# A change to a kernel

A Trainium2 kernel in raw Bass. Each change is traced through the code before it is run; then its result is given, and at the end why.

## The inputs

From the reference program:

~~~python
D_MODEL = 2048
BATCH = 1
SEQ = 256
DEPTH = 1
CTX_LEN = 256
GRID_W = 64
EPS = 1e-6
N_MOD = 6
D_MIX = D_MODEL
HY_W = D_MIX // 2
HY_GROUPS = 8
HY_ORDER = 2
HY_PROJ = (HY_ORDER + 1) * HY_W
HY_CONV = 3
HY_POS_EMB = 33
HY_FILT_H = 64
HY_TARGET = 1e-2
HY_FAST = 0.3
HY_SLOW = 1.5
SSD_W = D_MIX - HY_W
SSD_HEADDIM = 64
SSD_HEADS = SSD_W // SSD_HEADDIM
SSD_GROUPS = 2
SSD_HPG = SSD_HEADS // SSD_GROUPS
SSD_STATE = 128
SSD_CONV = 3
SSD_CHUNK = 128
SSD_XBC = SSD_W + 2 * SSD_GROUPS * SSD_STATE
SSD_DT = 2 * SSD_HEADS
PROJ_W = HY_PROJ + SSD_XBC + SSD_DT + SSD_W
D_FF = 4 * D_MODEL
CHUNK = 64
D_MIX_2 = D_MODEL
D_CONV = D_MIX_2 // 2
D_SSM = D_MIX_2 - D_CONV
CONV_WIDTH = 31
SSM_GROUP = 16
SSM_GROUPS = D_SSM // SSM_GROUP
SSM_STATE = 64
N_MEM = 256
MEM_HEADS = 4
MEM_HEAD_DIM = D_MODEL // MEM_HEADS
PEER_HEADS = 8
PEER_KEYS = 128
PEER_EXPERTS = PEER_KEYS * PEER_KEYS
PEER_DKEY = 128
PEER_HALF = PEER_DKEY // 2
PEER_TOPK = 16
PEER_BLOCK = 128
F32 = jnp.float32
def setup_inputs(seed=0):
    out = dict(first_inputs(seed))
    for name, value in second_inputs(seed + 1).items():
        if name != "x":
            out[name + "_2"] = value
    return out
def setup_inputs(seed=0):
    import zlib
    import numpy as np
    out = dict(_drawn_inputs(seed))
    spreads = {}
    factors = {'ctx': 4.897,
     'c_ctx': 5.324,
     'hy_conv_b': 2.906,
     'hy_norm_w': 3.822,
     'ssd_conv_b': 5.938,
     'ssd_d': 5.463,
     'ssd_norm_w': 3.812,
     'conv_ln_b_2': 4.011,
     'ssm_lam_re_2': 64.0,
     'norm_mem_g_2': 8.0,
     'mem_norm_g_2': 6.605,
     'norm_ffn_g_2': 8.0,
     'peer_w_q_2': 3.109,
     'peer_keys_2': 3.09,
     'peer_u_2': 3.458,
     'peer_v_2': 3.113}
    for name, (base, spread) in spreads.items():
        noise = np.random.default_rng([zlib.crc32(name.encode()), seed]).standard_normal(out[name].shape)
        drawn = base * np.exp(spread * noise) if base else spread * noise
        out[name] = jnp.asarray(drawn.astype(out[name].dtype))
    for name, factor in factors.items():
        out[name] = (out[name] * factor).astype(out[name].dtype)
    return out
~~~

## The kernel

This version passes the check below. Parts that the changes do not touch are left out, as marked.

~~~python
import math
from contextlib import ExitStack
import numpy as np
import concourse.bass as bass
from concourse import mybir
F32 = mybir.dt.float32
F32R = mybir.dt.float32r
U32 = mybir.dt.uint32
ALU = mybir.AluOpType
ACT = mybir.ActivationFunctionType
AX_X = mybir.AxisListType.X
P = 128
T = 256
TT = T // P
D = 2048
KD = D // P
EPS = 1e-6
RING = 4
HALF = 8
SLOTS = 4
QUARTER = 4
NORM_BANK = 7
BANK = 512
HY = 1024
HT = HY // P
HY_TILES = 3 * HT
XBC_TILES = 12
Z_TILES = 8
GRID = 64
HEADS = 16
HEAD = 64
# ... lines 32 to 36 left out
PEER_HEADS = 8
KEYS = 128
TOPK = 16
TWO_PI = 6.283185
PARAM_COLS = dict(
    cond=2 * KD, b_ada=6 * KD, norm1=KD, hy_conv_w=3 * HY_TILES, hy_conv_b=HY_TILES,
    hy_bias=2 * HT, hy_norm=HT, ssd_conv_w=3 * XBC_TILES, ssd_conv_b=XBC_TILES, ssd_d=HT,
    ssd_norm=HT, norm2=KD, final1=KD, norm_mix=KD, conv_b=HT, ln_g=HT, ln_b=HT, grp_conv=HT,
    grp_ssm=HT, norm_mem=KD, mem_norm=KD, norm_ffn=KD, final2=KD, ssm_d=HT, lam_re=PAIRS,
    lam_im=PAIRS, log_dt=PAIRS, dt_bias=2 * HEADS, a_log=2 * HEADS, conv_w=CONV31 * HT,
    filt=4,
)
PARAM_AT, N_PARAM = {}, 0
# ... lines 50 to 56 stand in the diff
    N_CONST += _n
def spread(ap, axis, n):
    v = ap.unsqueeze(axis)
    shape = list(v.shape)
    shape[axis] = n
    return v.broadcast_to(shape)
class Signal:
    def __init__(self, sem):
        self.sem, self.base = sem, 0
class Chain:
    def __init__(self, sem):
        self.sem, self.n, self.per, self.i = sem, 0, 0, None
    def step(self, eng, ins):
        ins.then_inc(self.sem, 1)
        self.n += 1
        eng.wait_ge(self.sem, self.n if self.i is None else self.i * self.per + self.n)
# ... lines 73 to 79 left out
class Core:
    def __init__(self, nc, ctx, dram):
        self.nc, self.dram, self.ctx = nc, dram, ctx
        self.sb = lambda name, shape, dt=F32: ctx.enter_context(nc.sbuf_tensor(name, shape, dt))
        self.ring = self.sb("ring", [P, RING, HALF, P])
        self.hi = self.sb("weights_hi", [P, SLOTS, QUARTER, P], F32R)
        self.lo = self.sb("weights_lo", [P, SLOTS, QUARTER, P], F32R)
        self.params = self.sb("params", [P, N_PARAM])
        self.consts = self.sb("consts", [P, N_CONST])
        self.ones = self.sb("ones", [P, P])
        self.small = self.sb("small", [P, 4])
        self.mod = self.sb("mod", [P, 6 * KD, 2])
        self.gain = self.sb("gain", [P, 3 * KD])
        self.x = self.sb("x", [P, KD, T])
        self.ps = ctx.enter_context(nc.psum_tensor("ps", [P, 8, BANK], F32))
        self.landed = [self.sem(f"weights_landed{s}") for s in range(RING)]
        self.rounded, self.split, self.multiplied = (self.sem(f"weights_{n}") for n in ("rounded", "split", "multiplied"))
        self.moved, self.summed, self.shaped = (self.sem(f"tile_{n}") for n in ("moved", "summed", "shaped"))
        self.source_rounded, self.source_split = self.sem("source_rounded"), self.sem("source_split")
        self.quarters, self.tiles, self.moves, self.shapes, self.sources = 0, 0, 0, 0, 0
        self.begun = False
        self.norm_signals = [Signal(self.sem(f"norm_{n}")) for n in ("squared", "summed", "rooted", "scaled")]
        self.hyena_signals = {n: self.sem(f"hyena_{n}") for n in ("turned", "token", "spectrum", "product", "result")}
        self.dve = Chain(self.sem("vector_step"))
        self.act = Chain(self.sem("scalar_step"))
        self.pool = Chain(self.sem("gpsimd_step"))
        self.prm = {n: self.params[:, PARAM_AT[n]:PARAM_AT[n] + c] for n, c in PARAM_COLS.items()}
        self.cst = {n: self.consts[:, CONST_AT[n]:CONST_AT[n] + c] for n, c in CONST_COLS.items()}
        self.squares = self.consts[:, CONST_AT["tri_f"]:CONST_AT["tri_f"] + T]
    def sem(self, name):
# ... lines 110 to 122 stand in the diff
            sp.dma_start(core.ring[:, s], core.block(next_w[0], next_w[1] + s)).then_inc(core.landed[s], 16)
def make_hi(core, act, g, i, per, base):
    slot, at = g // 2 % RING, g % 2 * QUARTER
    if g % 2 == 0:
        act.wait_ge(core.landed[slot], i * (2 * per) + 16 * (base // 8 + g // 8 + 1))
    act.wait_ge(core.multiplied, i * per + (base + g + 1))
    act.activation(core.hi[:, g % SLOTS], core.ring[:, slot, at:at + QUARTER], ACT.Copy).then_inc(core.rounded, 1)
def make_lo(core, dve, g, i, per, base):
    slot, at = g // 2 % RING, g % 2 * QUARTER
    dve.wait_ge(core.rounded, i * per + (base + g + 1))
    dve.tensor_tensor(core.lo[:, g % SLOTS], core.ring[:, slot, at:at + QUARTER],
                      core.hi[:, g % SLOTS].bitcast(F32), ALU.subtract).then_inc(core.split, 1)
def begin(core, eng, make, per, base, begun, source=None, quarters=SLOTS):
    for g in range(SLOTS):
        if source is not None and g < quarters:
# ... lines 138 to 144 stand in the diff
            for g in range(s * quarters + SLOTS, (s + 1) * quarters + SLOTS):
                if g < per or not last:
                    make(core, eng, g, i, per, base)
# ... lines 148 to 154 stand in the diff
def first_of_next(core, eng, make, base):
    return lambda g: make(core, eng, g, 0, 2 * SLOTS, base)
def add_squares(core, dve, n, scratch):
    x = core.x[:, n, :]
    core.dve.step(dve, dve.tensor_tensor(scratch, x, x, ALU.mult))
    core.dve.step(dve, dve.tensor_tensor(core.squares, core.squares, scratch, ALU.add))
def rms_stage(core, name, src, dst, tiles, gain, bias=None, squares=None, sum_result=False, store=None):
    nc, ps = core.nc, core.ps
    squared, summed, rooted, scaled = core.norm_signals
    own_squares = squares is None
    with ExitStack() as own:
# ... lines 166 to 169 left out
        group = tiles // 4
        with nc.Block() as block:
            @block.scalar
            def _(act):
                def squares_of(tensor, g):
# ... lines 175 to 205 left out
            def _(sp):
                if store is not None:
                    stored = core.sem("result_stored")
                    for g in range(4):
                        sp.wait_ge(scaled.sem, scaled.base + (g + 1) * group)
                        at = slice(g * group, (g + 1) * group)
                        sp.dma_start(store[:, at, :], dst[:, at, :]).then_inc(stored, 16)
                    sp.wait_ge(stored, 64)
            @block.vector
            def _(dve):
                dve.wait_ge(rooted.sem, rooted.base + 1)
                core.dve.step(dve, dve.reciprocal(rstd[:], std[:]))
                for t in range(tiles):
                    dve.scalar_tensor_tensor(dst[:, t, :], src[:, t, :], gain[:, t:t + 1], rstd[:],
# ... lines 220 to 255 stand in the diff
            pool.dma_start(core.x[:], dram["x"]).then_inc(tables, 16)
            pool.dma_start(ctx_tile[:], dram["ctx"]).then_inc(tables, 16)
            for tile, name in const_loads:
                pool.dma_start(tile, dram[name]).then_inc(tables, 16)
            pool.wait_ge(tables, 16 * (3 + len(const_loads)))
            for j, src in enumerate((core.x, ctx_tile)):
                sum_tiles(core, pool, src[:], scratch[:, 0:KD, :], squares[:, j:j + 1, :])
        @block.vector
# ... lines 264 to 318 stand in the diff
    with nc.Block() as block:
        @block.scalar
        def _(act):
            for t in range(0, tiles, group):
                act.activation(dst[:, t:t + group, 0, :], src[:, t:t + group, :], ACT.Copy).then_inc(core.shaped, 1)
        @block.vector
        def _(dve):
            for t in range(0, tiles, group):
                dve.wait_ge(core.shaped, base + t // group + 1)
# ... lines 328 to 330 left out
class Norm:
    def __init__(self, src, gain, bias=None, squares=None):
        self.src, self.gain, self.bias, self.squares = src, gain, bias, squares
class Layer:
    def __init__(self, w, tiles, rhs, into=None, shape=None, finish=None, first=0, quarters=4, source=None, steps=0,
                 squares=False, norm=None):
        self.squares, self.norm = squares, norm
        self.w, self.tiles, self.rhs, self.into, self.shape, self.finish = w, tiles, rhs, into, shape, finish
        self.first, self.quarters, self.source, self.steps = first, quarters, source, steps
        self.unroll = 2 * SLOTS // quarters
        self.rounds, self.per = tiles // self.unroll, 2 * SLOTS
def sum_tiles(core, pool, src, scratch, out):
    step = lambda ins: core.pool.step(pool, ins)
    step(pool.tensor_tensor(scratch, src, src, ALU.mult))
    half = KD // 2
    while half:
# ... lines 347 to 360 stand in the diff
        core.moves += layer.tiles
        core.shapes += layer.tiles if layer.shape is not None else 0
        core.sources += layer.quarters if layer.source is not None else 0
    with ExitStack() as own:
        width = max([len(layer.rhs) for layer in layers if layer.into is None], default=0)
        sums = own.enter_context(nc.sbuf_tensor(f"{name}_sums", [P, 2, width, T], F32)) if width else None
        if norm is not None:
            std, rstd = (own.enter_context(nc.sbuf_tensor(f"{name}_{n}", [P, T], F32)) for n in ("std", "rstd"))
        block = own.enter_context(nc.Block())
# ... lines 370 to 373 left out
        def run(eng, make, source_of, take_of):
            starts = [source_of(layer) for layer in layers]
            begin(core, eng, make, layers[0].per, layers[0].Q, begun, starts[0], layers[0].quarters)
            for layer, after, start in zip(layers, layers[1:] + [None], starts[1:] + [None]):
                def follow(g):
                    if start is not None and g < after.quarters:
                        start(eng, g)
                    make(core, eng, g, 0, after.per, after.Q)
# ... lines 382 to 397 stand in the diff
        def _(pool):
            if squares_of is not None:
                pool.wait_ge(loaded, 16 * len(loads))
                sum_tiles(core, pool, loads[0][0], *squares_of)
        @block.scalar
        def _(act):
            if norm is not None:
                total = ps[:, 1, 0:T]
                if norm.squares is not None:
                    total = ps[:, NORM_BANK, 0:T]
                    act.wait_ge(summed.sem, summed.base + 1)
                act.activation(std[:], total, ACT.Sqrt, bias=core.small[:, EPS_COL:EPS_COL + 1],
                               scale=1.0 / D).then_inc(rooted.sem, 1)
            def source_of(layer):
                def source(act, q):
# ... lines 413 to 422 left out
                    act.activation(layer.rhs[0][:, at, 0, :], layer.source[:, at, :], ACT.Copy).then_inc(core.source_rounded, 1)
                return source if layer.source is not None else None
            def take_of(layer):
                def take(act, n, i, s):
                    act.wait_ge(core.multiplied, i * layer.per + (layer.Q + SLOTS + (s + 1) * layer.quarters))
                    for j, slot in enumerate(slots(layer, n, s)):
                        ins = act.activation(slot, ps[:, s % 2 + 2 * j, T:2 * T], ACT.Copy)
                    ins.then_inc(core.moved, 1)
# ... lines 431 to 436 stand in the diff
        def _(dve):
            if norm is not None:
                dve.wait_ge(rooted.sem, rooted.base + 1)
                core.dve.step(dve, dve.reciprocal(rstd[:], std[:]))
# ... lines 441 to 464 left out
            def take_of(layer):
                chained = core.dve.n
                def take(dve, n, i, s):
                    if s == 0 and layer.steps:
                        core.dve.loop(i, layer.steps * layer.unroll, chained)
                    dve.wait_ge(core.moved, i * layer.unroll + (layer.M + s + 1))
                    for j, slot in enumerate(slots(layer, n, s)):
                        ins = dve.tensor_tensor(slot, slot, ps[:, s % 2 + 2 * j, 0:T], ALU.add)
                    ins.then_inc(core.summed, 1)
                    if layer.shape is not None:
                        dve.wait_ge(core.shaped, i * layer.unroll + (layer.S + s + 1))
                    elif layer.finish is not None:
                        dve.wait_ge(core.summed, i * layer.unroll + (layer.N + s + 3))
                    if layer.finish is not None:
# ... lines 479 to 484 stand in the diff
                pe.wait_ge(core.source_split, layer.A + q + 1)
            pe.wait_ge(core.split, i * layer.per + (layer.Q + g + 1))
            for k in range(QUARTER):
                at, last = q * QUARTER + k, (q, k) == (layer.quarters - 1, QUARTER - 1)
                for part in ((core.lo, core.hi) if last else (core.hi, core.lo)):
                    for j, r in enumerate(layer.rhs):
                        if part is core.hi:
                            out, moving = ps[:, s % 2 + 2 * j, :], r[:, at].rearrange("p a t -> p (a t)")
                        else:
                            out, moving = ps[:, s % 2 + 2 * j, 0:T], r[:, at, 0, :]
                        mm = pe.matmul(out, part[:, g % SLOTS, k, :], moving,
                                       start=at == 0 and part is core.hi, stop=last and part is core.hi)
            mm.then_inc(core.multiplied, 1)
        @block.tensor
# ... lines 499 to 510 stand in the diff
        rooted.base += 1
        scaled.base += KD
def conv3_layer(core, w, tiles, rhs, first, dests, taps, bias, rows, source=None, norm=None):
    def centre(act, n, slots):
# ... lines 515 to 519 left out
        for dst, slot, g in zip(dests, slots, rows):
# ... lines 521 to 527 left out
    return Layer(w, tiles, rhs, shape=centre, finish=neighbours, first=first * 2, source=source, steps=len(rhs),
                 norm=norm)
def dt_stage(core, wdt, h_parts, ctx_parts, ssd, xbc, xbc_ctx):
    nc, ps = core.nc, core.ps
# ... lines 532 to 534 left out
    with ExitStack() as own:
        sb = lambda name: own.enter_context(nc.sbuf_tensor(f"dt_{name}", [P, 4, H2], F32))
        v, e, u, lnu, zero, den, rest = (sb(n) for n in ("v", "e", "u", "lnu", "zero", "den", "rest"))
# ... lines 538 to 540 left out
        rows = own.enter_context(nc.sbuf_tensor("dt_rows", [2 * H2, 2, 2, T], F32))
# ... lines 542 to 583 left out
                dve.tensor_tensor(w[:, :, 1, :], wdt[:], w[:, :, 0, :].bitcast(F32), ALU.subtract).then_inc(s["split"], 1)
                for j in range(2):
                    dve.wait_ge(s["products"], j + 1)
                    dve.tensor_copy(rows[:, j], ps[0:2 * H2, 3 + j, :].rearrange("p (a t) -> p a t", a=2)).then_inc(s["rows"], 1)
# ... lines 588 to 614 left out
    step = lambda ins: core.dve.step(dve, ins)
# ... lines 616 to 623 left out
    nc, ps, dram = core.nc, core.ps, core.dram
# ... lines 625 to 628 left out
        sb = lambda name, shape: own.enter_context(nc.sbuf_tensor(f"filt_{name}", shape, F32))
        fw1, fw2, hdn = sb("w1", [33, 64]), sb("w2", [64, 64]), sb("hdn", [64, T])
        fw3, window = sb("w3", [64, 2, HY]), sb("window", [P, TT, HY])
        tmp, norm = sb("tmp", [P, 4, BANK]), sb("norm", [P, HY])
# ... lines 633 to 731 left out
    nc, ps = core.nc, core.ps
    per = {"turned": 4, "token": 4, "spectrum": 2, "product": 12, "result": 2}
    s = core.hyena_signals
    after = {n: o * c for n, c in per.items()}
    spectrum = lambda c: 4 - 4 * c
    with ExitStack() as own:
        sb = lambda name, shape: own.enter_context(nc.sbuf_tensor(f"hy{o}_{name}", shape, F32))
# ... lines 739 to 801 left out
def ssd_state_stage(core, ssd, xbc, xbc_ctx):
    nc, ps = core.nc, core.ps
    F, B = 0, 1
    s = {n: core.sem(f"state_{n}") for n in ("turned", "token", "xdt", "weighted", "sum", "taken")}
# ... lines 806 to 809 left out
        sb = lambda name, shape: own.enter_context(nc.sbuf_tensor(f"st_{name}", shape, F32))
# ... lines 811 to 852 left out
                def take(j):
                    q, d = jobs[j]
                    dve.wait_ge(s["sum"], j + 1)
                    sums = ps[:, 4 + 2 * (j % 2):6 + 2 * (j % 2), :].rearrange("p g (h e) -> p (g h) e", e=HEAD)
                    etot = lambda q, d: spread(ssd.etot[:, q, heads(d)], 2, HEAD)
                    first = {F: 0, B: 1}[d]
                    dst = ssd.state[:, d, first if q >= 2 else 1 - first]
                    if j in (0, 2):
                        ins = dve.tensor_tensor(dst, sums, etot(5 - q, d), ALU.mult)
                    elif j in (1, 3):
                        ins = dve.tensor_tensor(dst, dst, sums, ALU.add)
                    else:
                        step(dve.tensor_tensor(dst, ssd.state[:, d, first], etot(q, d), ALU.mult))
                        ins = dve.tensor_tensor(dst, dst, sums, ALU.add)
                    ins.then_inc(s["taken"], 1)
                    dve.wait_ge(s["taken"], j + 1)
# ... lines 869 to 882 left out
    nc, ps = core.nc, core.ps
# ... lines 884 to 886 left out
        sb = lambda name, shape: own.enter_context(nc.sbuf_tensor(f"scan_{name}", shape, F32))
# ... lines 888 to 898 left out
                def sums(u):
                    c, h4 = units[u]
                    if u == 1:
                        pe.wait_ge(s["cbm"], 8)
                    if u >= 2:
                        pe.wait_ge(s["grown"], 2 * u - 2)
                    for d, tri in enumerate(("tri_f", "tri_b")):
                        for h in range(4):
                            hd = d * HEADS + 4 * h4 + h
                            mm = pe.matmul(ps[:, 2 * (u % 2) + d, h * P:(h + 1) * P],
                                           ssd.da[:, c, hd:hd + 1].broadcast_to([P, P]), core.cst[tri],
                                           start=True, stop=True)
                        mm.then_inc(s["cum"], 1)
# ... lines 912 to 981 left out
    nc, ps = core.nc, core.ps
    s = {n: core.sem(f"mixnorm_{n}") for n in ("squared", "summed", "rooted")}
    with ExitStack() as own:
        sb = lambda name, shape: own.enter_context(nc.sbuf_tensor(f"mn_{name}", shape, F32))
# ... lines 986 to 1020 left out
def gated(core, part, last=False):
    def finish(dve, n, slots):
        at = bass.ds(n + part * KD, 1)
        ins = dve.scalar_tensor_tensor(core.x[:, n, :], slots[0], core.mod[:, at, 0], core.x[:, n, :], ALU.mult, ALU.add)
        if last:
            core.dve.step(dve, ins)
            add_squares(core, dve, n, slots[0])
    return finish
def first_block(core):
# ... lines 1030 to 1032 left out
    with ExitStack() as mixer:
        sb = lambda name, shape, dt=F32: mixer.enter_context(nc.sbuf_tensor(name, shape, dt))
        u, xbc, zg = sb("u", [P, HY_TILES, T]), sb("xbc", [P, XBC_TILES, T]), sb("zg", [P, Z_TILES, T])
        xbc_ctx = sb("xbc_ctx", [P, XBC_TILES, T])
        ssd = Ssd()
        ssd.dt, ssd.da, ssd.cum, ssd.to_end, ssd.etot = (sb(f"ssd_{n}", [P, 4, 2 * HEADS])
# ... lines 1039 to 1048 stand in the diff
                split_stage(core, ctx_tile, ctx_parts, KD)
            with nc.sbuf_tensor("h_mix", [P, KD, T], F32) as h:
                def silu_z(act, n, slots):
                    return act.activation(zg[:, n, :], slots[0], ACT.Silu)
                linear_stage(core, "mix_in", [
                    conv3_layer(core, "w_mix", HY_TILES, [h_parts], 0, [u], core.prm["hy_conv_w"],
                                core.prm["hy_conv_b"], [GRID], h,
                                Norm(core.x, core.gain[:, 0:KD], shift[:, :, 0], xbc[:, 0, :])),
# ... lines 1057 to 1063 stand in the diff
            dft, inverse = sb2("dft", [P, TT, 6, P]), sb2("inverse", [P, 4, T])
            filters = sb2("filters", [P, 2, 6, HY])
            dft_loaded = core.sem("dft_loaded")
            with nc.Block() as block:
                @block.sync
                def _(sp):
                    sp.dma_start(dft[:], core.dram["dft"]).then_inc(dft_loaded, 16)
                    sp.dma_start(inverse[:], core.dram["inverse"]).then_inc(dft_loaded, 16)
                    sp.wait_ge(dft_loaded, 32)
# ... lines 1073 to 1075 left out
        with ExitStack() as scan:
            sb2 = lambda name, shape: scan.enter_context(nc.sbuf_tensor(name, shape, F32))
# ... lines 1078 to 1081 left out
        parts = sb("mix_parts", [P, KD, 2, T], F32R)
# ... lines 1083 to 1085 left out
    with nc.sbuf_tensor("mlp_parts", [P, KD, 2, T], F32R) as parts:
        with nc.sbuf_tensor("h_mlp", [P, KD, T], F32) as h:
# ... lines 1088 to 1090 left out
        with nc.sbuf_tensor("hidden", [P, MLP_TILES, 2, T], F32R) as hidden:
            def squared_relu(dve, n, slots):
                v, hi = slots[0], hidden[:, n, 0, :]
# ... lines 1094 to 1097 left out
            down = [Layer("w_mlp2", KD, [hidden[:, c * KD:(c + 1) * KD]], finish=gated(core, 5, c == chunks - 1),
                          first=c * 2 * KD, squares=c == chunks - 1, steps=3 if c == chunks - 1 else 0)
# ... lines 1100 to 1105 left out
    nc, dram = core.nc, core.dram
    s = {n: core.sem(f"s5_{n}") for n in ("loaded", "c_loaded", "cleared", "dt", "rate", "exp", "bounded", "sine")}
    W = HT * 64
    with ExitStack() as own:
        sb = lambda name, shape: own.enter_context(nc.sbuf_tensor(f"s5_{name}", shape, F32))
# ... lines 1111 to 1182 left out
    nc, ps = core.nc, core.ps
# ... lines 1184 to 1187 left out
        sb = lambda name, shape: own.enter_context(nc.sbuf_tensor(f"mix_{name}", shape, F32))
# ... lines 1189 to 1200 left out
                    pool.tensor_tensor(diag[:, f % 2], spread(core.cst["ident"], 1, CONV31), spread(taps, 2, P),
                                       ALU.mult).then_inc(s["diag"], 1)
# ... lines 1203 to 1296 left out
                    dve.tensor_tensor(p2[:], bu, sin, ALU.mult).then_inc(s["turned"], 1)
# ... lines 1298 to 1328 left out
    nc, ps = core.nc, core.ps
    s = {n: core.sem(f"gn_{n}") for n in ("sums", "squared", "centred", "rooted", "scaled", "silu", "ssm_out", "conv_out")}
    width = HT * P
    with ExitStack() as own:
        sb = lambda name, shape: own.enter_context(nc.sbuf_tensor(f"gn_{name}", shape, F32))
# ... lines 1334 to 1376 left out
    nc, ps = core.nc, core.ps
    Q, N = core.quarters, core.tiles
    blocks = D // BANK
    rounds = blocks // 2
# ... lines 1381 to 1391 left out
            def take(dve, n, i, s):
                dve.wait_ge(core.multiplied, i * (2 * KD) + (Q + SLOTS + (s + 1) * KD))
                dve.tensor_copy(v[:, :, n, :], ps[:, 2 * s:2 * s + 2, :]).then_inc(core.summed, 1)
# ... lines 1395 to 1413 left out
    core.begun = True
def attention_stage(core, q, k, v, out):
    nc, ps = core.nc, core.ps
# ... lines 1417 to 1420 left out
        sb = lambda name, shape: own.enter_context(nc.sbuf_tensor(f"att_{name}", shape, F32))
# ... lines 1422 to 1473 left out
    nc, ps = core.nc, core.ps
    s = {n: core.sem(f"top_{n}") for n in ("scores", "copied", "shifted", "exp", "ready", "turned", "taken")}
    with ExitStack() as own:
        sb = lambda name, shape, dt=F32: own.enter_context(nc.sbuf_tensor(f"top_{name}", shape, dt))
# ... lines 1478 to 1483 left out
        pick = sb("pick", [P, PEER_HEADS, TOPK, TOPK])
# ... lines 1485 to 1562 left out
def gates_stage(core, turned, gates):
    nc, ps = core.nc, core.ps
    GROUP = 8
# ... lines 1566 to 1568 left out
    with nc.sbuf_tensor("gates_right", [P, GROUP, KEYS], F32) as right:
        rounds = T // GROUP
# ... lines 1571 to 1573 left out
                pe.sem_inc(s["multiplied"], GROUP)
# ... lines 1575 to 1620 left out
def onto_stream(core, last=True):
    def finish(dve, n, slots):
        ins = dve.tensor_tensor(core.x[:, n, :], core.x[:, n, :], slots[0], ALU.add)
        if last:
            core.dve.step(dve, ins)
            add_squares(core, dve, n, slots[0])
    return finish
def second_block(core, out):
# ... lines 1629 to 1631 left out
    with ExitStack() as mixers:
        sb = lambda name, shape: mixers.enter_context(nc.sbuf_tensor(name, shape, F32))
        proj, conv = sb("proj", [P, 3 * HT, T]), sb("conv", [P, HT, T])
        with nc.sbuf_tensor("in2_parts", [P, KD, 2, T], F32R) as parts, nc.sbuf_tensor("h_in2", [P, KD, T], F32) as h:
# ... lines 1636 to 1651 left out
        with nc.sbuf_tensor("glu_parts", [P, HT, 2, T], F32R) as parts:
            glu_stage(core, y, parts, ("w_out_2", 0))
        with nc.sbuf_tensor("out2_parts", [P, KD, 2, T], F32R) as parts, nc.sbuf_tensor("h_out2", [P, KD, T], F32) as h:
# ... lines 1655 to 1657 left out
        sb = lambda name, shape, dt=F32: attention.enter_context(nc.sbuf_tensor(name, shape, dt))
        q, k, v = sb("q", [P, KD, T]), sb("k", [P, KD, T]), sb("v", [P, TT, 4, BANK])
        parts, h, mem = sb("att_parts", [P, KD, 2, T], F32R), sb("h_att", [P, KD, T]), sb("mem", [P, KD, T])
# ... lines 1661 to 1669 left out
    with nc.sbuf_tensor("expert_parts", [P, KD, 2, T], F32R) as parts, nc.sbuf_tensor("turned", [P, 3, T], F32) as turned:
        with ExitStack() as choice:
            sb = lambda name, shape: choice.enter_context(nc.sbuf_tensor(name, shape, F32))
            q, keys = sb("peer_q", [P, PEER_HEADS, T]), sb("peer_keys", [P, PEER_HEADS, KEYS])
            with nc.sbuf_tensor("h_ffn", [P, KD, T], F32) as h:
# ... lines 1675 to 1678 left out
        with nc.sbuf_tensor("gates", [P, KEYS, T], F32) as gates:
# ... lines 1680 to 1685 left out
            down = [Layer("w_v_tab", KD, [parts], finish=onto_stream(core, c == chunks - 1), first=c * 2 * KD,
                          source=gates[:, c * KD:(c + 1) * KD, :], squares=c == chunks - 1,
                          steps=3 if c == chunks - 1 else 0) for c in range(chunks)]
            linear_stage(core, "experts", [up, *down], None)
    rms_stage(core, "norm_last", core.x, core.x, KD, core.prm["final2"], squares=core.squares, store=out)
def second_layout(a, d):
# ... lines 1692 to 1705 left out
    over = lambda v: np.broadcast_to(v.reshape(HT, 8, 1, 64), (HT, 8, 16, 64))
# ... lines 1707 to 1715 left out
        core = Core(nc, ctx, dram)
        first_block(core)
        second_block(core, out)
def shape_constants():
    consts = np.zeros((P, N_CONST), np.float32)
    r = np.arange(P)
    at = lambda n: slice(CONST_AT[n], CONST_AT[n] + CONST_COLS[n])
    consts[:, at("ident")] = np.eye(P)
# ... lines 1724 to 1730 stand in the diff
    t = np.linspace(0.0, 1.0, T, dtype=f32)[:, None]
    bands = 16
    w = (f32(2.0 * math.pi) * np.arange(T, dtype=f32)[:, None] / f32(T)).astype(f32)
    f = np.linspace(1e-4, bands - 1, bands, dtype=f32)[None, :]
# ... lines 1735 to 1758 left out
def blocks(w, chunk=None):
    K, N = w.shape
# ... lines 1761 to 1763 left out
def row_blocks(w):
    N = w.shape[1]
    a = w.reshape(KD // 2, 2, P, N // BANK, BANK).transpose(3, 0, 2, 1, 4)
    return a.reshape(-1, P, 2 * BANK)
def feature_major(x):
    return x.reshape(T, KD, P).transpose(2, 1, 0)
def lay_out(i):
    a = {n: np.asarray(v) for n, v in i.items()}
    w_in = a["w_in"][0]
    o0, o1 = HY_TILES * P, (HY_TILES + XBC_TILES) * P
# ... lines 1774 to 1780 stand in the diff
        "filt_w1": a["filt_w1"][0], "filt_w2": a["filt_w2"][0], "filt_w3": a["filt_w3"][0],
    }
    rows = lambda v: np.broadcast_to(v.reshape(1, -1), (P, v.size))
    state = lambda v: v.reshape(PAIRS, P).T
# ... lines 1785 to 1809 left out
def kernel(**inputs):
# ... lines 1811 to 1814 left out
    dram = {n: nc.dram_tensor(f"in_{n}", v.shape, mybir.dt.from_np(v.dtype), kind="ExternalInput").ap()
# ... lines 1816 to 1820 left out
~~~

## The check

Each version is built for the chip and then run in the instruction-level simulator with its race detector on. The run must end, and the outputs must be finite and agree with the reference within bounds. A version can fail by a data race, a semaphore race, a deadlock, NaN or inf, wrong values, a read of memory that it has not written, or a refusal by the build. The simulator fills memory that was never written with NaN and refuses most reads of bytes that still belong to an earlier tile.

## Change 1, to the kernel above

~~~diff
--- before.py
+++ after.py
@@ -50,7 +50,7 @@
 for _name, _n in PARAM_COLS.items():
     PARAM_AT[_name] = N_PARAM
     N_PARAM += _n
-CONST_COLS = dict(ident=P, tri_f=P, tri_b=P, iota=T, group=2, halves=2, fold=2 * HEADS)
+CONST_COLS = dict(ident=P, tri_f=P, tri_b=P, iota=T, group=2, pick=8, fold=2 * HEADS)
 CONST_AT, N_CONST = {}, 0
 for _name, _n in CONST_COLS.items():
     CONST_AT[_name] = N_CONST
@@ -110,13 +110,20 @@
         return self.ctx.enter_context(self.nc.semaphore(name))
     def block(self, w, n):
         return self.dram[w][n].rearrange("p (k m) -> p k m", k=HALF)
-def stream(core, sp, w, count, next_w, first, base):
+def stream(core, sp, w, count, next_w, first, base, beside=None):
     rounds = count // RING
-    if rounds > 1:
+    def refill(i):
+        for s in range(RING):
+            sp.wait_ge(core.split, i * (2 * RING) + (base + 2 * s + 2))
+            sp.dma_start(core.ring[:, s], core.block(w, i * RING + (first + RING + s))).then_inc(core.landed[s], 16)
+            if beside is not None:
+                beside(i * RING + s)
+    if beside is not None:
+        for i in range(rounds - 1):
+            refill(i)
+    elif rounds > 1:
         with sp.Fori(0, rounds - 1) as i:
-            for s in range(RING):
-                sp.wait_ge(core.split, i * (2 * RING) + (base + 2 * s + 2))
-                sp.dma_start(core.ring[:, s], core.block(w, i * RING + (first + RING + s))).then_inc(core.landed[s], 16)
+            refill(i)
     for s in range(RING):
         sp.wait_ge(core.split, base + 2 * (count - RING + s) + 2)
         if next_w is not None:
@@ -138,7 +145,7 @@
             source(eng, g)
         if not begun:
             make(core, eng, g, 0, per, base)
-def split_and_take(core, eng, make, take, rounds, unroll, quarters, base, follow):
+def split_and_take(core, eng, make, take, rounds, unroll, quarters, base, follow, written_out=False):
     per = unroll * quarters
     def body(i, last):
         for s in range(unroll):
@@ -148,7 +155,10 @@
                 elif follow is not None:
                     follow(g - per)
             take(eng, i * unroll + s, i, s)
-    if rounds > 1:
+    if written_out:
+        for i in range(rounds - 1):
+            body(i, False)
+    elif rounds > 1:
         with eng.Fori(0, rounds - 1) as i:
             body(i, False)
     body(rounds - 1, True)
@@ -220,36 +230,105 @@
                                              ALU.mult, ALU.mult).then_inc(scaled.sem, 1)
     for signal, n in ((squared, 4 * (own_squares + sum_result)), (summed, 1), (rooted, 1), (scaled, tiles)):
         signal.base += n
-def start_stage(core, ctx_tile, const_loads, scratch, squares):
+class Modulation:
+    SLOTS = 4
+    def __init__(self, core, sb):
+        self.core = core
+        self.cond = sb("silu_c", [P, KD, 32], F32)
+        self.ring = sb("ada_ring", [P, self.SLOTS, HALF * P], F32)
+        self.rows = sb("mod_rows", [P, BANK], F32)
+        self.landed = [core.sem(f"ada_landed{s}") for s in range(self.SLOTS)]
+        self.used, self.copied, self.turned = (core.sem(f"ada_{n}") for n in ("used", "copied", "turned"))
+    def load(self, sp, n):
+        if n >= self.SLOTS:
+            sp.wait_ge(self.used, n - self.SLOTS + 1)
+        sp.dma_start(self.ring[:, n % self.SLOTS], self.core.dram["w_ada"][n]).then_inc(self.landed[n % self.SLOTS], 16)
+    def bank(self, part):
+        return 4 + 2 * (part % 2)
+    def multiply(self, pe, part, k):
+        if k == 0 and part >= 2:
+            pe.wait_ge(self.copied, part - 1)
+        for h in range(2):
+            n = (part * KD + k) * 2 + h
+            slot = n % self.SLOTS
+            pe.wait_ge(self.landed[slot], 16 * (n // self.SLOTS + 1))
+            for j in (2 * h, 2 * h + 1):
+                mm = pe.matmul(self.core.ps[32 * j:32 * j + 32, self.bank(part), :], self.cond[:, k, :],
+                               self.ring[:, slot, (j % 2) * BANK:(j % 2 + 1) * BANK], start=k == 0, stop=k == KD - 1)
+            mm.then_inc(self.used, 1)
+    def sums(self, part):
+        return self.core.ps[:, 5, part * 2 * KD:(part + 1) * 2 * KD]
+    def copy(self, act, part):
+        act.wait_ge(self.used, (part + 1) * 2 * KD)
+        if part:
+            act.wait_ge(self.turned, part)
+        act.activation(self.rows[:], self.core.ps[:, self.bank(part), :], ACT.Copy).then_inc(self.copied, 1)
+    def turn(self, pe, part):
+        pe.wait_ge(self.copied, part + 1)
+        out = self.sums(part).rearrange("p (j s c) -> p j s c", s=4, c=2)
+        for s in range(4):
+            mm = pe.matmul(out[:, :, s, :], self.rows[:, s * P:(s + 1) * P], self.core.cst["pick"], start=True, stop=True)
+        mm.then_inc(self.turned, 1)
+    def finish(self, dve, part, last):
+        core, at = self.core, slice(part * KD, (part + 1) * KD)
+        dve.wait_ge(self.turned, last + 1)
+        return core.dve.step(dve, dve.tensor_tensor(
+            core.mod[:, at, :], self.sums(part).rearrange("p (n c) -> p n c", c=2),
+            spread(core.prm["b_ada"][:, at], 2, 2), ALU.add))
+    def gain(self, dve, n, norm, part, who):
+        core = self.core
+        dve.scalar_tensor_tensor(core.gain[:, n * KD:(n + 1) * KD], core.mod[:, part * KD:(part + 1) * KD, who],
+                                 1.0, core.prm[norm], ALU.add, ALU.mult)
+class ModulationBeside:
+    def __init__(self, mod, parts, tiles, spare):
+        self.mod, self.parts, self.tiles = mod, parts, tiles - spare
+        self.first = parts[0] * 2 * KD
+        self.steps = len(parts) * KD
+    def done(self, t):
+        return min(self.steps, (t + 1) * self.steps // self.tiles)
+    def first_loads(self, sp):
+        for n in range(self.mod.SLOTS):
+            self.mod.load(sp, self.first + n)
+    def loads(self, sp, slot):
+        upto = lambda n: min(2 * self.steps, self.mod.SLOTS + 2 * self.steps * n // (2 * self.tiles))
+        for n in range(upto(slot), upto(slot + 1)):
+            self.mod.load(sp, self.first + n)
+    def tensor(self, pe, t):
+        for m in range(self.done(t - 1), self.done(t)):
+            self.mod.multiply(pe, self.parts[m // KD], m % KD)
+        for j, part in enumerate(self.parts):
+            if self.over(j) + 2 == t:
+                self.mod.turn(pe, part)
+    def over(self, j):
+        return next(t for t in range(2 * self.tiles) if self.done(t) >= (j + 1) * KD)
+    def scalar(self, act, t):
+        for j, part in enumerate(self.parts):
+            if self.over(j) + 1 == t:
+                self.mod.copy(act, part)
+    def vector(self, dve):
+        for part in self.parts:
+            self.mod.finish(dve, part, self.parts[-1])
+            if part == 4:
+                self.mod.gain(dve, 2, "norm2", 4, 0)
+def start_stage(core, mod, ctx_tile, const_loads, scratch, squares):
     nc, ps, dram = core.nc, core.ps, core.dram
-    loaded, made, split_c, ready = (core.sem(n) for n in ("inputs_loaded", "silu_made", "silu_split", "silu_ready"))
+    loaded, cleared, made = (core.sem(n) for n in ("inputs_loaded", "silu_cleared", "silu_made"))
     tables = core.sem("tables_loaded")
-    blocks = 6 * D // BANK
-    turned = core.sem("mod_turned")
-    with ExitStack() as own:
-        silu_c = own.enter_context(nc.sbuf_tensor("silu_c", [P, KD, 2], F32))
-        zeros = own.enter_context(nc.sbuf_tensor("zeros", [P, KD, P], F32))
-        c4 = own.enter_context(nc.sbuf_tensor("silu_parts", [P, KD, P], F32R))
-        rows = own.enter_context(nc.sbuf_tensor("mod_rows", [4, 2, BANK], F32))
-        block = own.enter_context(nc.Block())
-        mod_sums = ps[:, 4, 0:12 * KD].rearrange("p (n c) -> p n c", c=2)
-        rounds = blocks // 2
+    with nc.Block() as block:
         @block.sync
         def _(sp):
             sp.dma_start(core.params[:], dram["params"]).then_inc(loaded, 16)
+            for n in range(4 * KD):
+                mod.load(sp, n)
             for s in range(RING):
-                sp.dma_start(core.ring[:, s], core.block("w_ada", s)).then_inc(core.landed[s], 16)
-            stream(core, sp, "w_ada", blocks * HALF, ("w_mix", 0), 0, 0)
+                sp.dma_start(core.ring[:, s], core.block("w_mix", s)).then_inc(core.landed[s], 16)
         @block.scalar
         def _(act):
             act.wait_ge(loaded, 16)
-            act.activation(silu_c[:], core.prm["cond"].rearrange("p (k c) -> p k c", c=2), ACT.Silu).then_inc(made, 1)
-            act.wait_ge(split_c, 1)
-            act.wait_ge(made, 1)
-            act.activation(c4[:, :, 0:2], silu_c[:], ACT.Copy).then_inc(made, 1)
-            begin(core, act, make_hi, 2 * KD, 0, False)
-            split_and_take(core, act, make_hi, lambda act, n, i, s: None, rounds, 2, KD, 0,
-                           first_of_next(core, act, make_hi, blocks * KD))
+            act.wait_ge(cleared, 1)
+            act.activation(mod.cond[:, :, 0:2], core.prm["cond"].rearrange("p (k c) -> p k c", c=2), ACT.Silu).then_inc(made, 1)
+            for part in range(2):
+                mod.copy(act, part)
         @block.gpsimd
         def _(pool):
             pool.dma_start(core.consts[:], dram["consts"]).then_inc(tables, 16)
@@ -264,55 +343,27 @@
         def _(dve):
             dve.sem_inc(core.multiplied, SLOTS)
             dve.sem_inc(core.summed, 2)
+            dve.memset(mod.cond[:], 0.0).then_inc(cleared, 1)
             dve.memset(core.ones[:], 1.0)
             for col, value in ((EPS_COL, EPS), (ZERO_COL, 0.0), (QUARTER_COL, 0.25)):
                 dve.memset(core.small[:, col:col + 1], value)
-            core.dve.step(dve, dve.memset(zeros[:], 0.0))
-            dve.tensor_copy(c4[:], zeros[:]).then_inc(split_c, 1)
-            dve.wait_ge(made, 2)
-            dve.tensor_tensor(c4[:, :, 2:4], silu_c[:], c4[:, :, 0:2].bitcast(F32), ALU.subtract).then_inc(ready, 1)
-            def take(dve, n, i, s):
-                dve.wait_ge(core.multiplied, i * (2 * KD) + (SLOTS + (s + 1) * KD))
-                dve.tensor_copy(rows[:, s], ps[0:4, s, :]).then_inc(core.summed, 1)
-            begin(core, dve, make_lo, 2 * KD, 0, False)
-            split_and_take(core, dve, make_lo, take, rounds, 2, KD, 0,
-                           first_of_next(core, dve, make_lo, blocks * KD))
-            dve.wait_ge(turned, blocks)
-            core.dve.step(dve, dve.tensor_tensor(core.mod[:], mod_sums, spread(core.prm["b_ada"], 2, 2), ALU.add))
-            for n, (norm, part, who) in enumerate((("norm1", 1, 0), ("norm1", 1, 1), ("norm2", 4, 0))):
-                dve.scalar_tensor_tensor(core.gain[:, n * KD:(n + 1) * KD], core.mod[:, part * KD:(part + 1) * KD, who],
-                                         1.0, core.prm[norm], ALU.add, ALU.mult)
+            for part in range(2):
+                mod.finish(dve, part, 1)
+            for who in range(2):
+                mod.gain(dve, who, "norm1", 1, who)
         @block.tensor
         def _(pe):
-            def multiply(i, b, ks):
-                for k in ks:
-                    pe.wait_ge(core.split, i * (2 * KD) + (b * KD + k + 1))
-                    for m, w in enumerate((core.hi, core.lo)):
-                        mm = pe.matmul(ps[:, b % 2, :], c4[:, k, :], w[:, k % SLOTS].rearrange("p k m -> p (k m)"),
-                                       start=(m, k) == (0, 0), stop=(m, k) == (1, KD - 1))
-                    mm.then_inc(core.multiplied, 1)
-            def turn(i, b):
-                pe.wait_ge(core.summed, i * 2 + (b + 3))
-                for j in range(BANK // P):
-                    mm = pe.matmul(mod_sums[:, i * 8 + (b * 4 + j), :], rows[:, b % 2, j * P:(j + 1) * P],
-                                   core.cst["halves"][0:4, :], start=True, stop=True)
-                mm.then_inc(turned, 1)
-            first, rest = range(KD // 2), range(KD // 2, KD)
-            pe.wait_ge(ready, 1)
-            multiply(0, 0, range(KD))
+            pe.wait_ge(made, 1)
+            for k in range(KD):
+                mod.multiply(pe, 0, k)
             pe.wait_ge(tables, 16 * (3 + len(const_loads)))
-            with pe.Fori(0, rounds - 1) as i:
-                for b in range(2):
-                    multiply(i, b + 1, first)
-                    turn(i, b)
-                    multiply(i, b + 1, rest)
-            multiply(rounds - 1, 1, first)
-            turn(rounds - 1, 0)
-            multiply(rounds - 1, 1, rest)
-            turn(rounds - 1, 1)
-    core.quarters += blocks * KD
-    core.tiles += blocks
-    core.begun = True
+            for k in range(4):
+                mod.multiply(pe, 1, k)
+            mod.turn(pe, 0)
+            for k in range(4, KD):
+                mod.multiply(pe, 1, k)
+            mod.turn(pe, 1)
+    core.begun = False
 def split_stage(core, src, dst, tiles):
     nc, group = core.nc, 4
     base = core.shapes
@@ -347,14 +398,17 @@
         step(pool.tensor_tensor(scratch[:, 0:half, :] if half > 1 else out, scratch[:, 0:half, :],
                                 scratch[:, half:2 * half, :], ALU.add))
         half //= 2
-def linear_stage(core, name, layers, next_w, loads=(), begin_next=True, squares_of=None):
+def linear_stage(core, name, layers, next_w, loads=(), begin_next=True, squares_of=None, beside=None):
     nc, ps = core.nc, core.ps
     loaded = core.sem(f"{name}_loaded") if loads else None
     squares = any(layer.squares for layer in layers)
     norm = layers[0].norm
     _, summed, rooted, scaled = core.norm_signals
     begun, begin_next = core.begun, begin_next and next_w is not None
+    before = 0
     for layer in layers:
+        layer.before = before
+        before += layer.tiles
         layer.Q, layer.N, layer.M, layer.S, layer.A = core.quarters, core.tiles, core.moves, core.shapes, core.sources
         core.quarters += layer.tiles * layer.quarters
         core.tiles += layer.tiles
@@ -382,16 +436,20 @@
                 if after is None:
                     follow = first_of_next(core, eng, make, core.quarters) if begin_next else None
                 split_and_take(core, eng, make, take_of(layer), layer.rounds, layer.unroll, layer.quarters, layer.Q,
-                               follow)
+                               follow, beside is not None)
                 if layer.steps and make is make_lo:
                     core.dve.end(layer.rounds)
         @block.sync
         def _(sp):
             for tile, source in loads:
                 sp.dma_start(tile, core.dram[source]).then_inc(loaded, 16)
+            if beside is not None:
+                beside.first_loads(sp)
             for layer, after in zip(layers, layers[1:] + [None]):
+                at = layer.before * layer.quarters // 2
                 stream(core, sp, layer.w, layer.tiles * layer.quarters // 2,
-                       next_w if after is None else (after.w, after.first), layer.first, layer.Q)
+                       next_w if after is None else (after.w, after.first), layer.first, layer.Q,
+                       None if beside is None else lambda n: beside.loads(sp, at + n))
             if loads:
                 sp.wait_ge(loaded, 16 * len(loads))
         @block.gpsimd
@@ -431,6 +489,8 @@
                     if layer.shape is not None:
                         act.wait_ge(core.summed, i * layer.unroll + (layer.N + s + 3))
                         layer.shape(act, n, slots(layer, n, s)).then_inc(core.shaped, 1)
+                    if beside is not None:
+                        beside.scalar(act, layer.before + n)
                 return take
             run(act, make_hi, source_of, take_of)
         @block.vector
@@ -479,6 +539,8 @@
                         layer.finish(dve, n, slots(layer, n, s))
                 return take
             run(dve, make_lo, source_of, take_of)
+            if beside is not None:
+                beside.vector(dve)
         def products(pe, layer, i, s, q):
             g = s * layer.quarters + q
             if layer.source is not None and s == 0:
@@ -499,12 +561,20 @@
         def _(pe):
             if norm is not None and norm.squares is not None:
                 pe.matmul(ps[:, NORM_BANK, 0:T], core.ones[:], norm.squares, start=True, stop=True).then_inc(summed.sem, 1)
+            def tiles(layer, i):
+                for s in range(layer.unroll):
+                    pe.wait_ge(core.summed, i * layer.unroll + (layer.N + s + 1))
+                    for q in range(layer.quarters):
+                        products(pe, layer, i, s, q)
+                    if beside is not None:
+                        beside.tensor(pe, layer.before + i * layer.unroll + s)
             for layer in layers:
-                with pe.Fori(0, layer.rounds) as i:
-                    for s in range(layer.unroll):
-                        pe.wait_ge(core.summed, i * layer.unroll + (layer.N + s + 1))
-                        for q in range(layer.quarters):
-                            products(pe, layer, i, s, q)
+                if beside is not None:
+                    for i in range(layer.rounds):
+                        tiles(layer, i)
+                else:
+                    with pe.Fori(0, layer.rounds) as i:
+                        tiles(layer, i)
     core.begun = begin_next
     if norm is not None:
         summed.base += norm.squares is not None
@@ -1039,10 +1109,11 @@
                                                          for n in ("dt", "da", "cum", "to_end", "etot"))
         with ExitStack() as projections:
             sb2 = lambda name, shape, dt=F32: projections.enter_context(nc.sbuf_tensor(name, shape, dt))
+            mod = Modulation(core, sb2)
             wdt = sb2("wdt", [P, KD, 2 * HEADS])
             h_parts, ctx_parts = (sb2(n, [P, KD, 2, T], F32R) for n in ("h_parts", "ctx_parts"))
             with nc.sbuf_tensor("context", [P, KD, T], F32) as ctx_tile:
-                start_stage(core, ctx_tile, [(wdt[:], "w_dt")], u, xbc[:, 0:2, :])
+                start_stage(core, mod, ctx_tile, [(wdt[:], "w_dt")], u, xbc[:, 0:2, :])
                 shift = core.mod[:, 0:KD, :]
                 rms_stage(core, "norm_ctx", ctx_tile, ctx_tile, KD, core.gain[:, KD:2 * KD], shift[:, :, 1],
                           xbc[:, 1, :])
@@ -1057,7 +1128,7 @@
                     conv3_layer(core, "w_mix", XBC_TILES, [h_parts, ctx_parts], HY_TILES, [xbc, xbc_ctx],
                                 core.prm["ssd_conv_w"], core.prm["ssd_conv_b"], [GRID, T]),
                     Layer("w_mix", Z_TILES, [h_parts], shape=silu_z, first=2 * (HY_TILES + XBC_TILES)),
-                ], ("w_out", 0))
+                ], ("w_out", 0), beside=ModulationBeside(mod, (2, 3, 4, 5), HY_TILES + XBC_TILES + Z_TILES, 4))
             dt_stage(core, wdt, h_parts, ctx_parts, ssd, xbc, xbc_ctx)
         with ExitStack() as hyena:
             sb2 = lambda name, shape: hyena.enter_context(nc.sbuf_tensor(name, shape, F32))
@@ -1724,7 +1795,7 @@
     consts[:, at("tri_f")] = r[:, None] <= r[None, :]
     consts[:, at("tri_b")] = r[:, None] >= r[None, :]
     consts[:, at("iota")] = np.arange(T)
-    consts[:4, at("halves")] = np.arange(4)[:, None] % 2 == np.arange(2)
+    consts[:, at("pick")] = (r[:, None] // 32 == np.arange(8) // 2) & (r[:, None] % 32 == np.arange(8) % 2)
     consts[:, at("fold")] = r[:, None] % (2 * HEADS) == np.arange(2 * HEADS)
     consts[:, at("group")] = (r[:, None] // 16) % 2 == np.arange(2)
     f32 = np.float32
@@ -1774,7 +1845,7 @@
     o2 = o1 + 2 * HEADS
     d = {
         "x": feature_major(a["x"][0]), "ctx": feature_major(a["ctx"][0]),
-        "w_ada": row_blocks(a["w_ada"][0]),
+        "w_ada": a["w_ada"][0].reshape(KD, P, 6, 2, HALF * P).transpose(2, 0, 3, 1, 4).reshape(-1, P, HALF * P),
         "w_mix": blocks(np.concatenate([w_in[:, :o1], w_in[:, o2:]], axis=1)),
         "w_dt": w_in[:, o1:o2].reshape(KD, P, 2 * HEADS).transpose(1, 0, 2),
         "w_out": blocks(a["w_out"][0]), "w_mlp1": blocks(a["w_mlp1"][0]), "w_mlp2": blocks(a["w_mlp2"][0], D),
~~~

### Trace

1. Hunks in order.
 - `CONST_COLS`: `halves=2` becomes `pick=8`, so the consts tile widens by 6 columns.
 - `stream`: gains `beside`; refills are written out in Python and call `beside(i * RING + s)`.
 - `split_and_take`: gains `written_out`.
 - `Modulation` is new: tiles `cond`, `ring` (4 slots), `rows`; PSUM banks 4, 6 and 5; semaphores `ada_landed0..3`, `used`, `copied`, `turned`. `ModulationBeside` is a schedule by tile and by ring slot.
 - `start_stage`: only parts 0 and 1 are computed; `w_mix` blocks 0..3 go into `core.ring`; `core.quarters` and `core.tiles` no longer advance; `begun` is False.
 - `linear_stage`: `layer.before`, `beside` calls on sync, scalar, vector and tensor.
 - `first_block`: passes `beside` with parts (2, 3, 4, 5), 44 tiles, spare 4.
 - Host side: `pick` table, new `w_ada` layout.

2. Layout. `transpose(2, 0, 3, 1, 4)` gives blocks in the order (part, k, h), matching `n = (part * KD + k) * 2 + h`. Quadrant j holds columns j*512 onward. `turn` takes slice s, so the feature tile is 4j+s, which is the `(j s c)` order of `sums`. `pick[r, 2j+c]` selects row 32j+c. All 128 rows of the bank are written, since `cond` is 32 wide and zeroed. Values agree.

3. PSUM. Does an open group lose its bits? Each `start=k == 0` output covers one 32-partition quadrant, and the Trainium skill's PSUM page says the clear covers the bank by the quadrants written. The four groups are therefore independent. The layer uses banks 0..3 (`s % 2 + 2 * j`), the norm bank 7; modulation uses 4, 6 and 5. Bank 4 is reused by part 2 only after `wait_ge(self.copied, 1)`. Bank 5 is read by vector only after `turned >= last + 1`. Closed. Output starts 0/32/64/96 are the column-tile positions that the tensor page allows.

4. Start stage. `cond`: memset, `cleared`, Silu, `made`, then PE. Part 0: 32 increments of `used`; `copy(0)` waits 32. `copy(1)` waits `used >= 64` and `turned >= 1`, and PE issues `turn(0)` after four steps of part 1 without waiting for `copy(1)`. Loads 0..63: load n waits `used >= n - 3`, so a slot is overwritten only after its product. `pick` is read after `tables`. `b_ada` follows `loaded` through `made`, `used` and `turned`. Closed.

5. Does dropping the old counts break mix_in? Q = 0 and N = 0. `make_hi` g=0 waits `landed[0] >= 16` (one load) and `multiplied >= 1` (seeded with 4). PE waits `summed >= 1` (seeded with 2). `begun` False makes `begin` fill all four hi/lo slots. Closed.

6. Space in mix_in, in bytes beyond Core: u 24576, xbc 12288, zg 8192, xbc_ctx 12288, ssd 2560, modulation 20480, wdt 2048, the two parts 65536, h_mix 16384, sums 4096, std and rstd 2048: total 170496. The gates stage of the passing kernel holds expert_parts 32768, turned 3072, gates 131072, gates_right 4096: 171008 beyond the same Core. The mix_in total is 512 lower, while consts grow by 24. It fits.

7. The schedule on PE. `tiles = 44 - 4 = 40`, `steps = 64`, `done(t) = (t + 1) * 64 // 40`. Trip t=0: m=0, n=64 and 65. t=9 reaches 16 steps; `copy(2)` falls at t=10, `turn(2)` at t=11. t=19 reaches 32 steps; `copy(3)` at t=20 waits `turned >= 3`, met at t=11. Part 4 starts at t=20 and needs `copied >= 3`, given at t=10. No cycle here.

8. The schedule of loads. `upto(n) = min(128, 4 + 128 * n // 80)`. `first_loads` issues relative 0..3. Slot 0: upto 4 to 5, load 4, waiting for one relative use, given by tile 0. Slot 1: loads 5 and 6, the latter waiting for 3 uses, given by tile 1, whose blocks 2 and 3 are already in the ring. Slot 43: upto(43) = 4 + 68 = 72, upto(44) = 4 + 70 = 74, so loads 72 and 73; the latter needs 70 uses, given by t=21 (`done(21)` = 35). This is fed.

9. Is every slot visited? `beside` is called only inside `refill`, and `for i in range(rounds - 1)` makes `(rounds - 1) * RING` calls. The first layer has 24 tiles: `count = 24 * 4 // 2 = 48`, `rounds = 12`, 44 calls, slots 0..43. The tail loop `for s in range(RING):` waits on `split` and loads the next layer's blocks; it has no `beside` call. The second layer's `at` is 24 * 4 // 2 = 48. Slots 44..47 are never passed to `loads`.

10. Does a later call make up the gap? `loads` runs `range(upto(slot), upto(slot + 1))`, with no memory of what was issued. upto(48) = 4 + 6144 // 80 = 80. Relative loads 74..79, absolute 138..143, are never issued by anyone.

11. Consequence on PE. `done(22)` = 36 and `done(23)` = 38, so tile 23 runs m = 36 and 37. For m = 37: part 4, k = 5, n = (64 + 5) * 2 = 138, slot 2. It executes `pe.wait_ge(self.landed[slot], 16 * (n // self.SLOTS + 1))`, that is `ada_landed2 >= 560`. Slot 2 received loads 2, 6, ..., 134: 34 loads, 544.

12. Can a later load raise `ada_landed2`? Sync passes the tail, since tile 23's layer products come before `beside.tensor`, and reaches slot 48. There the next load is n = 144, with `sp.wait_ge(self.used, 141)`. `used` stands at 138 with PE stopped. Sync waits for PE and PE waits for sync; scalar and vector then starve on `multiplied`. This holds on every schedule.

13. Remaining places. The second layer would likewise skip slots 68..71 (upto 112 to 119). `rows` is guarded by `turned`; `finish` writes parts 2..5, of which the stage's printed lines read only part 4, in `gain`, behind the step in `finish`. The 3-D `out[:, :, s, :]` against an 8-column moving operand has matching counts; the Trainium skill does not say more on that.

14. Weighing: no race or wrong value precedes tile 23 of mix_in, and space closes. The certain fault is the six loads dropped at the layer boundary, so the forecast is a hang with PE on `ada_landed2` and sync on `ada_used`.

Verdict before the run: it deadlocks (chance of passing: 3 in 100).

### Result

The version deadlocked.

~~~text
DeadlockException: Deadlock detected!
simulate(): machine quiescent with 35 timeline(s) still parked — deadlock:
  core 0 I-1358: parked on SemWait { wait: SyncWait { sync_type: semaphore, id: 106, ant_name: Some("weights_multiplied"), wait_mode: sem_ge_imm, wait_value: Some(101), wait_reg: None }, receive_overhead_ns: 8 }
  core 0 I-2052: parked on SemWait { wait: SyncWait { sync_type: semaphore, id: 104, ant_name: Some("weights_rounded"), wait_mode: sem_ge_imm, wait_value: Some(101), wait_reg: None }, receive_overhead_ns: 7 }
[cut]
~~~

## Trying a fix

Steps 9 to 12 found it: `weights_multiplied` stuck below 101 means 4 seeded plus 96 products, so PE stopped after tile 23; vector's `weights_rounded` 101 follows. The message is cut before PE's park. The tail of `stream` must make the missing `beside` calls, at both layer boundaries.

~~~diff
--- before.py
+++ after.py
@@ -129,4 +129,6 @@
         if next_w is not None:
             sp.dma_start(core.ring[:, s], core.block(next_w[0], next_w[1] + s)).then_inc(core.landed[s], 16)
+        if beside is not None:
+            beside(count - RING + s)
 def make_hi(core, act, g, i, per, base):
     slot, at = g // 2 % RING, g % 2 * QUARTER
~~~

Slots 0 to 87 are now all visited, so relative loads 0 to 127 are issued once, in order. Slot 47 ends with load 79, which needs 76 uses; tile 23 supplies them, and its blocks are already split. `turn(5)` comes at tile 41 of 44. No space changes. The remaining risk is what tile 23 hid: the later copies, `finish` and the stages after them, whose waits all add up on the printed lines. Chance of passing: 88 in 100.

The patched version passed the check.

The run confirms, in the simulator and not on a chip, that the tail call cures the hang at the first boundary and gets past the second; it gives up nothing of the change. The third layer's tail makes the call too, but by then no load is left. The forecast's "waits all add up on the printed lines" claims too much: most later stages stand on left-out lines. That part was a guess, which the pass bears out.

## Why change 1 failed

The rule is in the code: each `landed` wait in `multiply` counts loads, those after `first_loads` come only from `loads`, and `loads` keeps no record, so the slot ranges passed to it must join until the last load is issued. Before the change no side work hung on `stream`: `w_ada` went through the same ring as the other weights, and its tail had the next matrix's blocks to fetch.

A chip would hang too: the Trainium skill's page on debugging hangs lists unsatisfiable semaphore waits as a cause.

The trace in hindsight. The forecast was right, and by the real cause; steps 9 to 12 decided it. One detail is off: step 12 has scalar and vector both starve on `multiplied`, but vector's `make_lo` waits on `rounded`, as the message's `weights_rounded` line shows; the hang is the same. Step 6's space sum assumes that the left-out lines allocate nothing more in the two stages it compares. The patched version's pass settles, for the checker, the doubts over space, the strided `turn` output and the PSUM quadrants.

To carry over. When side work is hung on a streaming loop by slot number and keeps no record of what it has issued, list the slots that are really passed, the loop's separate tail included, and check at each layer boundary that the ranges join with no gap while side work is left.
